# A change to a kernel

A Trainium2 kernel in Tile. Each change is traced through the code before it is run; then its result is given, and at the end why.

## The inputs

From the reference program:

~~~python
D_MODEL = 1024
BATCH = 1
SEQ = 1024
DEPTH = 1
RET_HEADS = 4
RET_DK = 128
RET_DV = 256
RET_CHUNK = 128
SWA_HEADS = 8
SWA_KV_HEADS = 2
SWA_DH = 64
WINDOW = 128
D_FF = 4 * D_MODEL
EPS = 1e-6
RET_QK = RET_HEADS * RET_DK
RET_V = RET_HEADS * RET_DV
SWA_Q = SWA_HEADS * SWA_DH
SWA_KV = SWA_KV_HEADS * SWA_DH
IN_SPLITS = (RET_QK, RET_QK, RET_V, RET_V, SWA_Q, SWA_KV, SWA_KV, D_MODEL, D_MODEL)
D_IN = sum(IN_SPLITS)
SPLIT_IDX = tuple(int(i) for i in np.cumsum(IN_SPLITS)[:-1])
MIX_WIDTH = D_MODEL
POOL_WIDTH = MIX_WIDTH // 2
POOL_WINDOWS = (2, 4, 8, 16)
N_POOL_GROUPS = len(POOL_WINDOWS)
POOL_GROUP_WIDTH = POOL_WIDTH // N_POOL_GROUPS
ATTN_WIDTH = MIX_WIDTH - POOL_WIDTH
HEAD_DIM = 64
N_HEADS = ATTN_WIDTH // HEAD_DIM
IN_WIDTH = POOL_WIDTH + 3 * ATTN_WIDTH + N_HEADS
D_FF_2 = 4 * D_MODEL
BLOCK_Q = 128
LN_EPS = 1e-5
NEG_INF = -1e30
ALPHA = float((2.0 * DEPTH) ** 0.25)
BETA = float((8.0 * DEPTH) ** -0.25)
_drawn_inputs = setup_inputs
def setup_inputs(seed=0):
    out = dict(first_inputs(seed))
    for name, value in second_inputs(seed + 1).items():
        if name != "x":
            out[name + "_2"] = value
    return out
def setup_inputs(seed=0):
    import zlib
    import numpy as np
    out = dict(_drawn_inputs(seed))
    spreads = {}
    factors = {'post_mix_norm': 3.557,
     'pre_mlp_norm': 4.133,
     'post_mlp_norm': 4.521,
     'b_f_2': 4.328,
     'pool_scale_2': 3.191,
     'ln2_b_2': 2.667}
    for name, (base, spread) in spreads.items():
        noise = np.random.default_rng([zlib.crc32(name.encode()), seed]).standard_normal(out[name].shape)
        drawn = base * np.exp(spread * noise) if base else spread * noise
        out[name] = __import__('jax').numpy.asarray(drawn.astype(out[name].dtype))
    for name, factor in factors.items():
        out[name] = (out[name] * factor).astype(out[name].dtype)
    return out
~~~

## The kernel

This version passes the check below. Parts that the changes do not touch are left out, as marked.

~~~python
from contextlib import ExitStack
import numpy as np
import concourse.bass as bass
import concourse.tile as tile
from concourse import mybir
from concourse._compat import with_exitstack
F32 = mybir.dt.float32
R32 = mybir.dt.float32r
BF16 = mybir.dt.bfloat16
AF = mybir.ActivationFunctionType
ALU = mybir.AluOpType
T = 1024
D = 1024
EPS = 1e-6
LN_EPS = 1e-5
ALPHA = float(2.0 ** 0.25)
# ... lines 17 to 20 left out
BIG = 3.0e38
class Act:
    def __init__(self, pool, nk, tag, name):
        self.pool, self.nk, self.tag, self.name = pool, nk, tag, name
        self.t = {}
    def tile(self, part, th, kp):
        key = (part, th, kp)
        if key not in self.t:
            self.t[key] = self.pool.tile(
                [128, 2, 512], R32, tag=self.tag, name=f"{self.name}{part}{th}{kp}")
        return self.t[key]
    def rhs(self, part, k, th):
        return self.tile(part, th, k // 2)[:, k % 2, :]
    def lhs(self, part, k, t):
        return self.tile(part, t // 4, k // 2)[:, k % 2, (t % 4) * 128:(t % 4 + 1) * 128]
@with_exitstack
def body(ctx, tc, I, out, cfg):
    nc = tc.nc
    pool = lambda name, **kw: ctx.enter_context(tc.tile_pool(name=name, **kw))
    cp = pool("const", bufs=1)
    sp = pool("sb", bufs=1)
    pp = pool("ps", bufs=1, space=bass.MemoryType.PSUM)
    dp = pool("dr", bufs=1, space=bass.MemoryType.DRAM)
    B = cfg
    def big(tag, dt=F32, name="big", shape=(128, 1024)):
        return sp.tile(list(shape), dt, tag=tag, name=name, bufs=B[tag])
    def half(tag="e", dt=F32, name="half", shape=(128, 512)):
        return sp.tile(list(shape), dt, tag=tag, name=name, bufs=B[tag])
    def small(w=8, name="small"):
        return sp.tile([128, w], F32, tag="s", name=name, bufs=B["s"])
    def psum(tag, shape=(128, 512)):
        return pp.tile(list(shape), F32, tag=tag, name="ps_" + tag, bufs=B["ps" + tag])
    act = nc.scalar.activation
    tt = nc.vector.tensor_tensor
    stt = nc.vector.scalar_tensor_tensor
    ptt = nc.gpsimd.tensor_tensor
    dma = nc.sync.dma_start
    def copy(out, in_, scale=1.0):
        act(out, in_, AF.Copy, scale=scale)
    def load(src, n=1024, name="raw", tag="raw"):
        t = sp.tile([128, 1040 if tag == "raw" else 1024], F32, tag=tag, name=name, bufs=B[tag])
        dma(out=t[:, :n], in_=src)
        return t
    def split(dst_h, dst_l, src):
        copy(dst_h, src)
        tt(dst_l, src, dst_h.bitcast(F32), ALU.subtract)
    def weights(src, n=1024, tag="w"):
        raw = load(src, n)
        wd = 1040 if tag == "w" else 1024
        h = sp.tile([128, wd], R32, tag=tag, name="wh", bufs=B[tag])
        l = sp.tile([128, wd], R32, tag=tag, name="wl", bufs=B[tag])
# ... lines 72 to 101 stand in the diff
    upper = cp.tile([128, 128], F32, name="upper")
    vec = cp.tile([128, 128], F32, name="vec")
    junk = cp.tile([128, 512], BF16, name="junk")
    dma(out=vec, in_=I["vec"])
    NV = {}
    o = 0
    for nm, w in VEC:
        NV[nm] = vec[:, o:o + w]
        o += w
    mhalf = NV["mhalf"]
    hT = Act(sp, 8, "a", "hT")
    hT.pool = type("P", (), {"tile": lambda self, s, d, tag, name: sp.tile(s, d, tag=tag, name=name, bufs=B[tag])})()
# ... lines 114 to 122 stand in the diff
                g = NV["g_pre"][:, k:k + 1]
# ... lines 124 to 150 stand in the diff
    def ths(th):
        return slice(th * 512, (th + 1) * 512)
    def stack_q(dst):
        def ev(th, ps, scaled=True):
            q = half("e", name="q32")
            H = half("e", R32, name="qH")
            L = half("e", R32, name="qL")
            if scaled:
                tt(q, ps, Rbc[:, ths(th)], ALU.mult)
            else:
                copy(q, ps)
            split(H, L, q)
            for i in range(2):
                s = slice(i * 64, (i + 1) * 64)
                dma(out=dst[i][0:64, ths(th)].bitcast(F32), in_=H[s].bitcast(F32))
                dma(out=dst[i][64:128, ths(th)].bitcast(F32), in_=L[s].bitcast(F32))
        return ev
    def stack_k(dst_h, dst_l):
        def ev(th, ps, scaled=True):
            q = half("e", name="k32")
            H = half("e", R32, name="kH")
            L = half("e", R32, name="kL")
            if scaled:
                tt(q, ps, Rbc[:, ths(th)], ALU.mult)
            else:
                copy(q, ps)
            split(H, L, q)
            for i in range(2):
                s = slice(i * 64, (i + 1) * 64)
                for o in (0, 64):
# ... lines 181 to 239 stand in the diff
    ms_d = [dp.tile([128, T], F32, name=f"ms{m}") for m in range(8)]
    def gate(src, m, dst):
        def ev(th, ps):
# ... lines 243 to 256 stand in the diff
    nc.vector.tensor_scalar(nsink, NV["sinks"], -1.0, None, ALU.mult)
    wA = I["w_in_a"]
    kh = [big("a", R32, "kh") for _ in range(2)]
    kl = [big("a", R32, "kl") for _ in range(2)]
    VVs = [big("a", R32, "VV", (128, 8, 128)) for _ in range(2)]
    ev_k = stack_k(kh, kl)
# ... lines 263 to 266 left out
    def ev_v(th, ps):
        v = half("e", name="v32")
        tt(v, ps, Rbc[:, ths(th)], ALU.mult)
        pt = psum("x", (128, 4, 128))
        for j in range(4):
            nc.tensor.transpose(pt[:, j, :], v[:, j * 128:(j + 1) * 128], ident)
        for g in range(2):
            V = VVs[g][:, 4 * th:4 * th + 4, :]
            split(V[:, :, 0:64], V[:, :, 64:128], pt[:, :, g * 64:(g + 1) * 64])
    for th in range(2):
        unit_half(wk, hT, th, 8, 0, ev_k)
        unit_half(wv, hT, th, 8, 0, ev_v)
    def q_units(g):
        qs = [big("a", R32, "qs") for _ in range(4)]
# ... lines 281 to 297 stand in the diff
        z = load(zs_d[m], name="zs", tag="t")
        act(z[:, :1024], z[:, :1024], AF.Sigmoid)
        def ev(th, ps):
            y = half("e", name="ys")
            tt(y, ps, z[:, ths(th)], ALU.mult)
            dma(out=ms_d[m][:, ths(th)], in_=y)
        for th in range(2):
# ... lines 305 to 327 stand in the diff
            pt = psum("x", (128, 4, 128))
            ps = psum("x", (128, 4, 128))
            for j in range(4):
                c = slice((4 * gq + j) * 128, (4 * gq + j + 1) * 128)
                nc.tensor.transpose(pt[:, j, :], kT[:, c], ident)
            for j in range(4):
                c = slice((4 * gq + j) * 128, (4 * gq + j + 1) * 128)
                nc.tensor.matmul(ps[:, j, :], lhsT=kT[:, c], rhs=qT[:, c], start=True, stop=True)
            kd.append(half("pt", name="kd", shape=(128, 4, 128)))
            copy(kd[-1], pt, scale=NV["ret_kd"][:, h:h + 1])
# ... lines 338 to 354 stand in the diff
                else:
                    nc.vector.tensor_copy(s2, kv)
                s = s2
            st = small(8, "bn")
            mv = small(8, "mv")
            nc.vector.bn_stats(st[:, 0:6], o)
            nc.vector.bn_aggr(mv[:, 0:2], st[:, 0:6])
            tt(mv[:, 2:3], mv[:, 1:2], NV["ret_eps"][:, h:h + 1], ALU.add)
            rsqrt(mv[:, 3:4], mv[:, 2:3])
# ... lines 364 to 379 stand in the diff
        act(z[:, :1024], z[:, :1024], AF.Sigmoid)
        ys = load(ms_d[m], name="ysl", tag="t")
        def ev(th, ps):
            y = half("e", name="yr")
            tt(y, ps, z[:, ths(th)], ALU.mult)
            ptt(y, y, ys[:, ths(th)], ALU.add)
            split(mT.rhs(0, m, th), mT.rhs(1, m, th), y)
        unit_a(I["w_ret_out"][m], retT, ev)
    def out_rows(wsrc):
        return [weights(wsrc[k * 128:(k + 1) * 128, :], tag="t" if k < 3 else "a") for k in range(8)]
    def natural(a, ws, t, ks):
        res = []
        for hf in range(2):
            ps = psum("m")
            mm3(ps, [([a.lhs(0, k, t), a.lhs(1, k, t)], [p[:, ths(hf)] for p in w])
                     for k, w in zip(ks, ws)])
            res.append(ps)
        return res
# ... lines 398 to 403 left out
    def to_act(a, t, halves_of):
        th, o = t // 4, (t % 4) * 128
        for kp in range(4):
            pt = psum("x", (128, 2, 256))
            for kk in range(2):
                for j in range(2):
                    k = 2 * kp + kk
                    nc.tensor.transpose(pt[:, kk, j * 128:(j + 1) * 128],
                                        halves_of[j][k // 4][:, (k % 4) * 128:(k % 4 + 1) * 128], ident)
            split(a.tile(0, th, kp)[:, :, o:o + 256], a.tile(1, th, kp)[:, :, o:o + 256], pt)
    def gain(name):
        t = big("gain", name=name)
        dma(out=t, in_=I[name].partition_broadcast(128))
        return t
    x1_d = [dp.tile([128, D], F32, name=f"x1{t}") for t in range(8)]
    x2_d = [dp.tile([128, D], F32, name=f"x2{t}") for t in range(8)]
    ws = out_rows(I["w_out"])
    g1, g2 = gain("post_mix_norm"), gain("pre_mlp_norm")
    h2T = new_act(8, "h2T")
# ... lines 423 to 436 stand in the diff
        rs = mean_rsqrt(q, EPS)
# ... lines 438 to 447 stand in the diff
            def ev_of(k):
                def ev(th, ps):
                    rl = half("e", name="relu")
                    act(rl, ps, AF.Relu)
                    H, L = uT.rhs(0, k, th), uT.rhs(1, k, th)
                    act(H, rl, AF.Square)
# ... lines 454 to 456 left out
            if g == 0:
                wu = [weights(w_up[k]) for k in range(3)]
                for th in range(2):
                    for k in range(3):
                        unit_half(wu[k], a, th, 8, 0, ev_of(k))
                unit_a(w_up[3], a, ev_of(3))
            else:
                for k in range(4):
                    unit_a(w_up[4 * g + k], a, ev_of(k))
# ... lines 466 to 471 stand in the diff
                    for hf in range(2):
                        tt(acc[t][:, ths(hf)], ps[hf], acc[t][:, ths(hf)], ALU.add)
                if g == 7:
                    final(t, acc[t])
    def first1(t, ps):
        acc = big("a", name="acc")
        for hf in range(2):
            copy(acc[:, ths(hf)], ps[hf])
        return acc
    x2T = new_act(8, "x2T")
    pend = []
# ... lines 483 to 500 stand in the diff
        def ev(t, ps):
# ... lines 502 to 508 stand in the diff
        bp = half("h", name="lsb", shape=(128, 4, 64))
        y, mn, s, z = (ap[:, i, :] for i in range(4))
        q, pre = bp[:, 0, :], bp[:, 1, :]
        f = F.rearrange("p t h -> p (t h)")
        stt(y, f, -1.0, f, ALU.mult, ALU.max)
        act(y, y, AF.Exp, scale=-1.0)
# ... lines 515 to 527 left out
        ones = half("e", name="ones2", shape=(128, 128))
        nc.vector.memset(ones, 1.0)
        ps = psum("x")
        nc.tensor.matmul(ps[:, :64], lhsT=upper, rhs=mn, start=True, stop=False)
        nc.tensor.matmul(ps[:, :64], lhsT=ones, rhs=pre, start=False, stop=True)
        copy(y, ps[:, :64], scale=-8.0)
        ps2 = psum("x")
        nc.tensor.transpose(ps2[:64, :128], y, ident)
        row = half("h", name="crow_sb", shape=(128, 128))
# ... lines 537 to 552 stand in the diff
        split(pw[:, 0, :], pw[:, 1, :], raw[:, :128])
        u = big("t", name="u")
        unit_a(wA2[8 + g], x2T, lambda th, ps: copy(u[:, ths(th)], ps))
        win = 2 << g
        src = u
        for i in range(g + 1):
# ... lines 559 to 568 stand in the diff
            split(H, L, src[:, ths(th)])
            ps = psum("m")
            mm3(ps, [([pw[:, i, :] for i in range(2)], [H, L])])
# ... lines 572 to 657 stand in the diff
            nc.vector.bn_stats(st[:, 6 * hf:6 * hf + 6], zs[hf])
        mv = small(8, "lmv")
        nc.vector.bn_aggr(mv[:, 0:2], st[:, 0:12].rearrange("p (c s) -> p c s", s=6))
        nc.vector.tensor_scalar(mv[:, 2:3], mv[:, 1:2], LN_EPS, None, ALU.add)
        rsqrt(mv[:, 3:4], mv[:, 2:3])
        for hf in range(2):
            z = zs[hf]
# ... lines 665 to 690 stand in the diff
        for hf in range(2):
            stt(acc[:, ths(hf)], xr[:, ths(hf)], ALPHA, ps[hf], ALU.mult, ALU.add)
        return acc
    gb = []
    def final2(t, acc):
        if t == 0:
            gb.append(gain("ln2_g_2"))
            gb.append(gain("ln2_b_2"))
# ... lines 699 to 704 stand in the diff
def _pack_a(w):
    K, N = w.shape
    return np.ascontiguousarray(
        w.reshape(K // 128, 128, N // 128, 128).transpose(2, 1, 0, 3).reshape(N // 128, 128, K))
def _pack_b(w):
# ... lines 710 to 735 left out
def host_arrays(inp):
# ... lines 737 to 751 left out
    vg = []
# ... lines 753 to 792 left out
    I = {n: nc.dram_tensor(f"in_{n}_dram", a.shape, F32, kind="ExternalInput").ap() for n, a in arrays.items()}
# ... lines 794 to 803 left out
~~~

## The check

Each version is built for the chip and then run in the instruction-level simulator with its race detector on. The run must end, and the outputs must be finite and agree with the reference within bounds. A version can fail by a data race, a semaphore race, a deadlock, NaN or inf, wrong values, a read of memory that it has not written, or a refusal by the build. The simulator fills memory that was never written with NaN and refuses most reads of bytes that still belong to an earlier tile. Tile gives a tile its slot at its first write; tiles of one tag take their slots in the order in which the code first writes them, while other ready work may be reordered; a deadlock over slots is found when the kernel is built.

## Change 1, to the kernel above

~~~diff
--- before.py
+++ after.py
@@ -72,30 +72,60 @@
         split(h[:, :n], l[:, :n], raw[:, :n])
         return h, l
     PASSES = ((0, 0), (0, 1), (1, 0))
-    def mm3(ps, terms):
+    def mm3_steps(ps, terms):
         n = 3 * len(terms)
         i = 0
         for L, R in terms:
             for a, b in PASSES:
                 nc.tensor.matmul(ps, lhsT=L[a], rhs=R[b], start=i == 0, stop=i == n - 1)
                 i += 1
-    def unit_half(w, a, th, nk, off, evict):
+            yield 3
+    def run(steps):
+        for _ in steps:
+            pass
+    def mm3(ps, terms):
+        run(mm3_steps(ps, terms))
+    def half_steps(w, a, th, nk, off, evict):
         ps = psum("m")
-        mm3(ps, [([p[:, off + k * 128:off + (k + 1) * 128] for p in w],
-                  [a.rhs(0, k, th), a.rhs(1, k, th)]) for k in range(nk)])
+        yield from mm3_steps(ps, [([p[:, off + k * 128:off + (k + 1) * 128] for p in w],
+                                   [a.rhs(0, k, th), a.rhs(1, k, th)]) for k in range(nk)])
         evict(th, ps)
-    def unit_a(src, a, evict, nk=8):
+    def unit_half(*args):
+        run(half_steps(*args))
+    def a_steps(src, a, evict, nk=8):
         w = weights(src, nk * 128)
         for th in range(2):
-            unit_half(w, a, th, nk, 0, evict)
-    def unit_b(srcs, a, evict, n):
+            yield from half_steps(w, a, th, nk, 0, evict)
+    def unit_a(*args):
+        run(a_steps(*args))
+    def b_steps(srcs, a, evict, n):
         ws = [weights(s, 4 * n) for s in srcs]
         for t in range(8):
             ps = psum("m")
-            mm3(ps[:, :n], [([a.lhs(0, k, t), a.lhs(1, k, t)],
-                             [p[:, (k % 4) * n:(k % 4 + 1) * n] for p in ws[k // 4]])
-                            for k in range(8)])
+            yield from mm3_steps(ps[:, :n], [([a.lhs(0, k, t), a.lhs(1, k, t)],
+                                              [p[:, (k % 4) * n:(k % 4 + 1) * n] for p in ws[k // 4]])
+                                             for k in range(8)])
             evict(t, ps)
+    def unit_b(*args):
+        run(b_steps(*args))
+    class Filler:
+        def __init__(self):
+            self.q = []
+            self.credit = 0.0
+        def add(self, *steps):
+            self.q.extend(steps)
+        def __call__(self, n):
+            self.credit += n
+            while self.credit > 0 and self.q:
+                try:
+                    self.credit -= next(self.q[0])
+                except StopIteration:
+                    self.q.pop(0)
+            if not self.q:
+                self.credit = 0.0
+        def drain(self):
+            self(1 << 30)
+    fill = Filler()
     def rsqrt(dst, src):
         ptt(dst, src, mhalf[:, 0:1].to_broadcast(list(dst.shape)), ALU.pow)
     ident = cp.tile([128, 128], F32, name="ident")
@@ -114,9 +144,10 @@
     APOOL = hT.pool
     def new_act(nk, name):
         return Act(APOOL, nk, "a", name)
+    ssq = [big("a", name="ssq", shape=(128, 2, 512)) for _ in range(2)]
     def load_xT(th):
         for kp in range(4):
-            raw = load(I["xT"][th, kp], name="xTraw")
+            raw = load(I["xT"][th, kp], name="xTraw", tag="a")
             h, l = hT.tile(0, th, kp), hT.tile(1, th, kp)
             for j in range(2):
                 k = 2 * kp + j
@@ -124,27 +155,33 @@
                 s = raw[:, j * 512:(j + 1) * 512]
                 copy(h[:, j, :], s, scale=g)
                 stt(l[:, j, :], s, g, h[:, j, :].bitcast(F32), ALU.mult, ALU.subtract)
+            S = ssq[th].rearrange("p j t -> p (j t)")
+            if kp == 0:
+                act(S, raw, AF.Square)
+            else:
+                act(raw, raw, AF.Square)
+                ptt(S, S, raw, ALU.add)
     r = cp.tile([128, 8], F32, name="r")
-    ss = small(16, "ss")
     Rbc = big("gain", name="Rbc")
     def sumsq(dst, src_halves):
         for i, s in enumerate(src_halves):
             act(junk, s, AF.Square, accum_out=dst[:, i:i + 1])
     def load_r():
-        for t in range(8):
-            raw = load(I["x"][t * 128:(t + 1) * 128, :], name="xraw")
-            sumsq(ss[:, 2 * t:2 * t + 2], [raw[:, 0:512], raw[:, 512:1024]])
-        ms = small()
-        s2 = ss.rearrange("p (t h) -> p t h", h=2)
-        tt(ms, s2[:, :, 0], s2[:, :, 1], ALU.add)
-        nc.vector.tensor_scalar(ms, ms, 1.0 / D, EPS, ALU.mult, ALU.add)
-        rsqrt(r, ms)
         ones = half("e", name="ones", shape=(128, 128))
         nc.vector.memset(ones, 1.0)
         for th in range(2):
+            S = ssq[th]
+            tt(S[:, 0, :], S[:, 0, :], S[:, 1, :], ALU.add)
             ps = psum("x")
             for j in range(4):
-                dg = half("e", name="dg", shape=(128, 128))
+                nc.tensor.matmul(ps[:, j:j + 1], lhsT=S[:, 0, j * 128:(j + 1) * 128], rhs=ones[:, 0:1],
+                                 start=True, stop=True)
+            rt = r[:, 4 * th:4 * th + 4]
+            nc.vector.tensor_scalar(rt, ps[:, 0:4], 1.0 / D, EPS, ALU.mult, ALU.add)
+            rsqrt(rt, rt)
+            ps = psum("x")
+            for j in range(4):
+                dg = half("h", name="dg", shape=(128, 128))
                 nc.vector.tensor_scalar(dg, ident, r[:, 4 * th + j:4 * th + j + 1], None, ALU.mult)
                 nc.tensor.matmul(ps[:, j * 128:(j + 1) * 128], lhsT=ones, rhs=dg, start=True, stop=True)
             copy(Rbc[:, th * 512:(th + 1) * 512], ps)
@@ -181,59 +218,58 @@
                     dma(out=dst_h[i][o:o + 64, ths(th)].bitcast(F32), in_=H[s].bitcast(F32))
                     dma(out=dst_l[i][o:o + 64, ths(th)].bitcast(F32), in_=L[s].bitcast(F32))
         return ev
-    swa_d = [[dp.tile([128, T], F32, name=f"swa{p}{k}") for k in range(4)] for p in range(2)]
-    def store_heads(dst, o2, heads, cols):
+    swa_d = [[dp.tile([256, T], F32, name=f"swa{p}{g}") for g in range(2)] for p in range(2)]
+    def store_heads(dst, o2, cols):
         for p in range(2):
-            for j, hd in enumerate(heads):
-                dma(out=dst[p][hd // 2][(hd % 2) * 64:(hd % 2 + 1) * 64, cols],
-                    in_=o2[p * 64:(p + 1) * 64, j, :])
-    def swa_attention(g, qs, kh, kl, VV):
-        bias = big("gain", name="bias")
-        dma(out=bias, in_=I["swa_bias"][g])
+            dma(out=dst[p][:, cols].rearrange("(h d) i -> d h i", d=64), in_=o2[p * 64:(p + 1) * 64])
+    def swa_scores(g, n, bias, qs, kh, kl):
+        W = 256 if n else 128
+        j0 = (n - 1) * 128 if n else 0
         b3 = bias.rearrange("p (r j) -> p r j", r=4)
-        for n in range(8):
-            W = 256 if n else 128
-            j0 = (n - 1) * 128 if n else 0
-            p = big("t", name="p", shape=(128, 4, 256))
-            st = small(16, "st")
-            for rr in range(2):
-                ps = psum("x")
-                for j in range(2):
-                    q = qs[2 * rr + j][:, n * 128:(n + 1) * 128]
-                    o = ps[:, j * 256:j * 256 + W]
-                    nc.tensor.matmul(o, lhsT=q, rhs=kh[:, j0:j0 + W], start=True, stop=False)
-                    nc.tensor.matmul(o, lhsT=q, rhs=kl[:, j0:j0 + W], start=False, stop=True)
-                    h = 2 * rr + j
-                    nc.vector.tensor_tensor_reduce(
-                        out=p[:, h, :W], in0=o, in1=b3[:, h, 256 - W:], scale=-0.125,
-                        scalar=nsink[:, 4 * g + h:4 * g + h + 1], op0=ALU.add, op1=ALU.min,
-                        accum_out=st[:, h:h + 1])
+        p = big("t", name="p", shape=(128, 4, 256))
+        st = small(16, "st")
+        for rr in range(2):
+            ps = psum("x")
+            for j in range(2):
+                q = qs[2 * rr + j][:, n * 128:(n + 1) * 128]
+                o = ps[:, j * 256:j * 256 + W]
+                nc.tensor.matmul(o, lhsT=q, rhs=kh[:, j0:j0 + W], start=True, stop=False)
+                nc.tensor.matmul(o, lhsT=q, rhs=kl[:, j0:j0 + W], start=False, stop=True)
+                h = 2 * rr + j
+                nc.vector.tensor_tensor_reduce(
+                    out=p[:, h, :W], in0=o, in1=b3[:, h, 256 - W:], scale=-0.125,
+                    scalar=nsink[:, 4 * g + h:4 * g + h + 1], op0=ALU.add, op1=ALU.min,
+                    accum_out=st[:, h:h + 1])
+        for h in range(4):
+            act(p[:, h, :W], p[:, h, :W], AF.Exp, bias=st[:, h:h + 1], scale=-1.0,
+                accum_out=st[:, 4 + h:5 + h])
+        es = small(8, "es")
+        tt(es[:, 0:4], st[:, 0:4], nsink[:, 4 * g:4 * g + 4], ALU.subtract)
+        act(es[:, 0:4], es[:, 0:4], AF.Exp)
+        tt(es[:, 0:4], es[:, 0:4], st[:, 4:8], ALU.add)
+        nc.vector.reciprocal(es[:, 4:8], es[:, 0:4])
+        for h in range(4):
+            nc.vector.tensor_scalar(p[:, h, :W], p[:, h, :W], es[:, 4 + h:5 + h], None, ALU.mult)
+        return p, j0, W // 128
+    def swa_values(g, n, VV, p, j0, nb):
+        pts = []
+        for b in range(nb):
+            pt = psum("x")
             for h in range(4):
-                act(p[:, h, :W], p[:, h, :W], AF.Exp, bias=st[:, h:h + 1], scale=-1.0,
-                    accum_out=st[:, 4 + h:5 + h])
-            es = small(8, "es")
-            tt(es[:, 0:4], st[:, 0:4], nsink[:, 4 * g:4 * g + 4], ALU.subtract)
-            act(es[:, 0:4], es[:, 0:4], AF.Exp)
-            tt(es[:, 0:4], es[:, 0:4], st[:, 4:8], ALU.add)
-            nc.vector.reciprocal(es[:, 4:8], es[:, 0:4])
-            ptt(p[:, :, :W], p[:, :, :W],
-                es[:, 4:8].rearrange("p (h o) -> p h o", o=1).to_broadcast([128, 4, W]), ALU.mult)
-            nb = W // 128
-            o2 = psum("x")
-            i = 0
-            for b in range(nb):
-                pt = psum("x")
-                for h in range(4):
-                    nc.tensor.transpose(pt[:, h * 128:(h + 1) * 128], p[:, h, b * 128:(b + 1) * 128], ident)
-                H = half("pt", R32, name="PTh")
-                L = half("pt", R32, name="PTl")
-                split(H, L, pt)
-                v = VV[:, j0 // 128 + b, :]
-                nc.tensor.matmul(o2, lhsT=v, rhs=H, start=b == 0, stop=False)
-                nc.tensor.matmul(o2, lhsT=v, rhs=L, start=False, stop=b == nb - 1)
-            os = half("pt", name="os", shape=(128, 4, 128))
-            copy(os.rearrange("p r i -> p (r i)"), o2)
-            store_heads(swa_d, os, range(4 * g, 4 * g + 4), slice(n * 128, (n + 1) * 128))
+                nc.tensor.transpose(pt[:, h * 128:(h + 1) * 128], p[:, h, b * 128:(b + 1) * 128], ident)
+            H = half("pt", R32, name="PTh")
+            L = half("pt", R32, name="PTl")
+            split(H, L, pt)
+            pts.append((H, L))
+            fill(SC)
+        o2 = psum("x")
+        for b, (H, L) in enumerate(pts):
+            v = VV[:, j0 // 128 + b, :]
+            nc.tensor.matmul(o2, lhsT=v, rhs=H, start=b == 0, stop=False)
+            nc.tensor.matmul(o2, lhsT=v, rhs=L, start=False, stop=b == nb - 1)
+        os = half("pt", name="os", shape=(128, 4, 128))
+        copy(os.rearrange("p r i -> p (r i)"), o2)
+        store_heads([swa_d[p][g] for p in range(2)], os, slice(n * 128, (n + 1) * 128))
     nsink = cp.tile([128, 8], F32, name="nsink")
     zr_d = [dp.tile([128, T], F32, name=f"zr{m}") for m in range(8)]
     zs_d = [dp.tile([128, T], F32, name=f"zs{m}") for m in range(8)]
@@ -243,14 +279,40 @@
             z = half("e", name="z")
             tt(z, ps, Rbc[:, ths(th)], ALU.mult)
             dma(out=dst[m][:, ths(th)], in_=z)
-        unit_a(src, hT, ev)
-    def act_from_dram(a, k, tiles):
-        raws = [load(t, name="rel") for t in tiles]
-        s = raws[0][:, :1024]
-        if len(raws) == 2:
-            tt(s, s, raws[1][:, :1024], ALU.add)
+        return a_steps(src, hT, ev)
+    def act_from_dram(a, k, summands, tag="e"):
         for th in range(2):
-            split(a.rhs(0, k, th), a.rhs(1, k, th), s[:, ths(th)])
+            ts = []
+            for tiles in summands:
+                t = half(tag, name="rel")
+                o = 0
+                for x in tiles:
+                    n = x.shape[0]
+                    dma(out=t[o:o + n, :], in_=x[:, ths(th)])
+                    o += n
+                ts.append(t)
+            if len(ts) == 2:
+                tt(ts[0], ts[0], ts[1], ALU.add)
+            split(a.rhs(0, k, th), a.rhs(1, k, th), ts[0])
+    def head_qk(h):
+        qT = big("t", name="qT")
+        kT = big("t", name="kT")
+        for i, dst in enumerate((qT, kT)):
+            unit_a(wA[14 + 2 * h + i], hT,
+                   lambda th, ps: tt(dst[:, ths(th)], ps, Rbc[:, ths(th)], ALU.mult))
+        return qT, kT
+    def head_vg(h):
+        v = [big("t", name="v", shape=(128, 4, 256)) for _ in range(2)]
+        sg = [big("t", name="sg", shape=(128, 4, 256)) for _ in range(2)]
+        def ev_v(t, ps):
+            copy(v[t // 4][:, t % 4, :], ps[:, :256], scale=r[:, t:t + 1])
+        def ev_g(t, ps):
+            s = half("h", name="sig", shape=(128, 256))
+            act(s, ps[:, :256], AF.Sigmoid, scale=r[:, t:t + 1])
+            stt(sg[t // 4][:, t % 4, :], ps[:, :256], r[:, t:t + 1], s, ALU.mult, ALU.mult)
+        unit_b(I["w_in_b"][2 * h], hT, ev_v, 256)
+        unit_b(I["w_in_b"][2 * h + 1], hT, ev_g, 256)
+        return v, sg
     load_xT(0)
     dma(out=ident, in_=I["ident"])
     dma(out=upper, in_=I["upper"])
@@ -281,17 +343,46 @@
         for j in range(2):
             unit_a(wA[2 + 2 * g + j], hT, stack_q(qs[2 * j:2 * j + 2]))
         return qs
-    qs = q_units(0)
-    swa_attention(0, qs, kh[0], kl[0], VVs[0])
-    qs = q_units(1)
-    for m in range(4):
-        gate(wA[6 + m], m, zs_d)
-    swa_attention(1, qs, kh[1], kl[1], VVs[1])
-    for m in range(4, 8):
-        gate(wA[6 + m], m, zs_d)
+    def q_steps(g, qs):
+        for j in range(2):
+            yield from a_steps(wA[2 + 2 * g + j], hT, stack_q(qs[2 * j:2 * j + 2]))
+    def new_qs():
+        return [big("a", R32, "qs") for _ in range(4)]
+    qs = [new_qs(), None]
+    run(q_steps(0, qs[0]))
+    def swa_bias(g):
+        bias = big("gain", name="bias")
+        dma(out=bias, in_=I["swa_bias"][g])
+        return bias
+    items = [(g, n) for g in range(2) for n in range(8)]
+    bias = [swa_bias(0), None]
+    state = {}
+    def scores(i):
+        if i >= len(items):
+            return
+        g, n = items[i]
+        if bias[g] is None:
+            bias[g] = swa_bias(g)
+        state[i] = swa_scores(g, n, bias[g], qs[g], kh[g], kl[g])
+    scores(0)
+    qs[1] = new_qs()
+    fill.add(q_steps(1, qs[1]), *[gate(wA[6 + m], m, zs_d) for m in range(8)])
+    fill(18)
+    scores(1)
     swaT = new_act(4, "swaT")
-    for k in range(4):
-        act_from_dram(swaT, k, [swa_d[0][k], swa_d[1][k]])
+    def load_swa(g):
+        for k in range(2):
+            act_from_dram(swaT, 2 * g + k, [[swa_d[p][g][k * 128:(k + 1) * 128, :]] for p in range(2)])
+    for i, (g, n) in enumerate(items):
+        fill(SA)
+        scores(i + 2)
+        fill(SB)
+        swa_values(g, n, VVs[g], *state.pop(i))
+        if i == 10:
+            load_swa(0)
+    load_swa(1)
+    fill.drain()
+    qk0 = head_qk(0)
     for m in range(8):
         if m % 2 == 0:
             w = weights(I["w_swa_out"][m // 2])
@@ -305,23 +396,6 @@
             unit_half(w, swaT, th, 4, (m % 2) * 512, ev)
     retT = new_act(8, "retT")
     gamma = 1.0 - np.exp2(-5.0 - np.arange(RET_H))
-    def head_proj(h):
-        qT = big("t", name="qT")
-        kT = big("t", name="kT")
-        for i, dst in enumerate((qT, kT)):
-            unit_a(wA[14 + 2 * h + i], hT,
-                   lambda th, ps: tt(dst[:, ths(th)], ps, Rbc[:, ths(th)], ALU.mult))
-        v = [big("t", name="v", shape=(128, 4, 256)) for _ in range(2)]
-        sg = [big("t", name="sg", shape=(128, 4, 256)) for _ in range(2)]
-        def ev_v(t, ps):
-            copy(v[t // 4][:, t % 4, :], ps[:, :256], scale=r[:, t:t + 1])
-        def ev_g(t, ps):
-            s = half("h", name="sig", shape=(128, 256))
-            act(s, ps[:, :256], AF.Sigmoid, scale=r[:, t:t + 1])
-            stt(sg[t // 4][:, t % 4, :], ps[:, :256], r[:, t:t + 1], s, ALU.mult, ALU.mult)
-        unit_b(I["w_in_b"][2 * h], hT, ev_v, 256)
-        unit_b(I["w_in_b"][2 * h + 1], hT, ev_g, 256)
-        return qT, kT, v, sg
     def retention(h, qT, kT, v, sg):
         AT, kd = [], []
         for gq in range(2):
@@ -338,17 +412,27 @@
             AT.append(half("pt", name="AT", shape=(128, 4, 128)))
             stt(AT[-1], ps, NV["ret_w"][:, h:h + 1],
                 upper.rearrange("p (o i) -> p o i", o=1).to_broadcast([128, 4, 128]), ALU.mult, ALU.mult)
+        fill(RP)
         s = None
+        ys = {}
+        def finish(n):
+            pt = psum("x")[:, :256]
+            for j in range(2):
+                nc.tensor.transpose(pt[:, j * 128:(j + 1) * 128], ys[n][:, j * 128:(j + 1) * 128], ident)
+            H, L = (retT.tile(p, n // 4, h)[:, :, (n % 4) * 128:(n % 4 + 1) * 128] for p in range(2))
+            split(H, L, pt.rearrange("p (k i) -> p k i", k=2))
         for n in range(8):
             c = slice(n * 128, (n + 1) * 128)
             vn = v[n // 4][:, n % 4, :]
+            if n < 7:
+                kv = psum("x")[:, :256]
+                nc.tensor.matmul(kv, lhsT=kd[n // 4][:, n % 4, :], rhs=vn, start=True, stop=True)
             o = psum("x")[:, :256]
             nc.tensor.matmul(o, lhsT=AT[n // 4][:, n % 4, :], rhs=vn, start=True, stop=n == 0)
+            fill(RC)
             if n:
                 nc.tensor.matmul(o, lhsT=qT[:, c], rhs=s, start=False, stop=True)
             if n < 7:
-                kv = psum("x")[:, :256]
-                nc.tensor.matmul(kv, lhsT=kd[n // 4][:, n % 4, :], rhs=vn, start=True, stop=True)
                 s2 = half("h", name="state", shape=(128, 256))
                 if n:
                     stt(s2, s, float(gamma[h] ** 128), kv, ALU.mult, ALU.add)
@@ -364,16 +448,18 @@
             y = half("h", name="ret_y", shape=(128, 256))
             stt(y, o, mv[:, 0:1], sg[n // 4][:, n % 4, :], ALU.subtract, ALU.mult)
             copy(y, y, scale=mv[:, 3:4])
-            pt = psum("x")[:, :256]
-            for j in range(2):
-                nc.tensor.transpose(pt[:, j * 128:(j + 1) * 128], y[:, j * 128:(j + 1) * 128], ident)
-            H, L = (retT.tile(p, n // 4, h)[:, :, (n % 4) * 128:(n % 4 + 1) * 128] for p in range(2))
-            split(H, L, pt.rearrange("p (k i) -> p k i", k=2))
+            ys[n] = y
+            fill(RC)
+            if n:
+                finish(n - 1)
+        fill(RC)
+        finish(7)
     for h in range(RET_H):
-        hp = head_proj(h)
-        retention(h, *hp)
-        for m in (2 * h, 2 * h + 1):
-            gate(wA[22 + m], m, zr_d)
+        qk = head_qk(h) if h else qk0
+        vg = head_vg(h)
+        fill.add(*[gate(wA[22 + m], m, zr_d) for m in (2 * h, 2 * h + 1)])
+        retention(h, *qk, *vg)
+        fill.drain()
     mT = new_act(8, "mT")
     for m in range(8):
         z = load(zr_d[m], name="zr", tag="t")
@@ -423,14 +509,16 @@
     prev = []
     for t in range(8):
         ps = natural(mT, ws, t, range(8))
-        xr = load(I["x"][t * 128:(t + 1) * 128, :], name="xres")
+        if t in (3, 5, 7):
+            to_act(h2T, t - 3, prev[t - 3:t - 1])
+        xr = load(I["x"][t * 128:(t + 1) * 128, :], name="xres", tag="t")
         q = small()
         sumsq(q, ps)
         rs = mean_rsqrt(q, EPS)
         xs = [half("e" if t % 2 else "pt", name="x1") for _ in range(2)]
         for hf in range(2):
             stt(xs[hf], ps[hf], rs, g1[:, ths(hf)], ALU.mult, ALU.mult)
-            ptt(xs[hf], xs[hf], xr[:, ths(hf)], ALU.add)
+            (ptt if t < 6 else tt)(xs[hf], xs[hf], xr[:, ths(hf)], ALU.add)
             dma(out=x1_d[t][:, ths(hf)], in_=xs[hf])
         q = small()
         sumsq(q, xs)
@@ -438,10 +526,8 @@
         for hf in range(2):
             stt(xs[hf], xs[hf], rs, g2[:, ths(hf)], ALU.mult, ALU.mult)
         prev.append(xs)
-        if len(prev) == 2:
-            to_act(h2T, t - 1, prev)
-            prev = []
-    def mlp(a, w_up, w_dn, first, final):
+    to_act(h2T, 6, prev[6:8])
+    def mlp(a, w_up, w_dn, first, final, late=lambda t: None):
         acc = [None] * 8
         for g in range(8):
             uT = new_act(4, "uT")
@@ -466,6 +552,8 @@
             ws = [weights(w_dn[(4 * g + k) * 128:(4 * g + k + 1) * 128, :], tag="t" if k < 3 else "w") for k in range(4)]
             for t in range(8):
                 ps = natural(uT, ws, t, range(4))
+                if g == 7:
+                    late(t)
                 if g == 0:
                     acc[t] = first(t, ps)
                 else:
@@ -483,18 +571,21 @@
     def final1(t, acc):
         if t == 0:
             pend.append(gain("post_mlp_norm"))
-        xr = load(x1_d[t], name="x1r")
+        xr = load(x1_d[t], name="x1r", tag="t")
         hv = [acc[:, ths(0)], acc[:, ths(1)]]
         q = small()
         sumsq(q, hv)
         rs = mean_rsqrt(q, EPS)
         stt(acc, acc, rs, pend[0], ALU.mult, ALU.mult)
-        ptt(acc, acc, xr[:, :1024], ALU.add)
+        (ptt if t < 6 else tt)(acc, acc, xr[:, :1024], ALU.add)
         dma(out=x2_d[t], in_=acc)
         pend.append(hv)
-        if t % 2:
-            to_act(x2T, t - 1, pend[-2:])
-    mlp(h2T, I["w_up"], I["w_down"], first1, final1)
+        if t == 7:
+            to_act(x2T, 6, pend[7:9])
+    def late1(t):
+        if t in (3, 5, 7):
+            to_act(x2T, t - 3, pend[t - 2:t])
+    mlp(h2T, I["w_up"], I["w_down"], first1, final1, late1)
     VV = [[big("a", R32, "VV2", (128, 2, 4, 128)) for _ in range(4)] for _ in range(2)]
     F = cp.tile([128, 8, 8], F32, name="F")
     def unit_v(b):
@@ -502,7 +593,7 @@
             V = VV[b][t // 2][:, t % 2]
             split(V[:, :, 0:64], V[:, :, 64:128], ps[:, 0:256].rearrange("p (h d) -> p h d", h=4))
             tt(F[:, t, 4 * b:4 * b + 4], ps[:, 256:260], NV["b_f"][:, 4 * b:4 * b + 4], ALU.add)
-        unit_b(I["w_in2_b"][b], x2T, ev, 260)
+        return b_steps(I["w_in2_b"][b], x2T, ev, 260)
     crow_d = dp.tile([64, 128], F32, name="crow")
     def decay_sums():
         ap = half("h", name="lsa", shape=(128, 4, 64))
@@ -537,16 +628,12 @@
         copy(row[:64, :], ps2[:64, :128])
         dma(out=crow_d, in_=row[:64, :])
     wA2 = I["w_in2_a"]
-    def qk_pair(m):
-        qs = [big("a", R32, "qs2") for _ in range(2)]
-        kh = [big("a", R32, "kh2") for _ in range(2)]
-        kl = [big("a", R32, "kl2") for _ in range(2)]
+    def qk_steps(m, qs, kh, kl):
         eq, ek = stack_q(qs), stack_k(kh, kl)
-        unit_a(wA2[2 * m], x2T, lambda th, ps: eq(th, ps, False))
-        unit_a(wA2[2 * m + 1], x2T, lambda th, ps: ek(th, ps, False))
-        return qs, kh, kl
+        yield from a_steps(wA2[2 * m], x2T, lambda th, ps: eq(th, ps, False))
+        yield from a_steps(wA2[2 * m + 1], x2T, lambda th, ps: ek(th, ps, False))
     pool_d = [dp.tile([128, T], F32, name=f"pool{g}") for g in range(4)]
-    att_d = [[dp.tile([128, T], F32, name=f"att{p}{k}") for k in range(4)] for p in range(2)]
+    att_d = [[dp.tile([64, T], F32, name=f"att{p}{h}") for h in range(8)] for p in range(2)]
     def pool_unit(g):
         raw = load(I["pool_w"][g], 128)
         pw = half("h", R32, name="poolw", shape=(128, 2, 128))
@@ -559,10 +646,12 @@
             st = 1 << i
             dst = big("t", name="win")
             ptt(dst[:, st:], src[:, st:], src[:, :T - st], ALU.add)
-            nc.vector.tensor_copy(dst[:, :st], src[:, :st])
+            nc.gpsimd.tensor_copy(dst[:, :st], src[:, :st])
             src = dst
         tt(src[:, :16], src[:, :16], NV["pool_fix"][:, 16 * g:16 * g + 16], ALU.mult)
         stt(src, src, 1.0 / win, u, ALU.mult, ALU.subtract)
+        return src, pw
+    def pool_mix(g, src, pw):
         for th in range(2):
             H = half("e", R32, name="dh")
             L = half("e", R32, name="dl")
@@ -572,86 +661,140 @@
             o = half("e", name="po")
             copy(o, ps, scale=NV["pool_scale"][:, g:g + 1])
             dma(out=pool_d[g][:, ths(th)], in_=o)
-    cmask = [None, None]
-    def att_head(h, q, kh, kl):
+    def att_bias(h):
         cb = big("gain", name="cb", shape=(128, 8, 128))
         dma(out=cb, in_=crow_d.rearrange("(t h) j -> h t j", h=8)[h].partition_broadcast(128))
-        cbf = cb.rearrange("p t j -> p (t j)")
-        if cmask[0] is None:
-            idr = cp.tile([128, 128], R32, name="identr")
-            copy(idr, ident)
-            mr = cp.tile([128, 128], R32, name="maskr")
-            raw = load(I["causal"], 128)
-            copy(mr, raw[:, :128])
-            cmask[0], cmask[1] = idr, mr
-        for a in range(4):
-            ps_ = []
-            st = small(16, "st2")
-            for ii in range(2):
-                i = 2 * a + ii
-                W = (i + 1) * 128
-                p = big("t", name="p2")
-                qi = q[:, i * 128:(i + 1) * 128]
-                prev = BIG
-                for c0 in range(0, W, 512):
-                    cw = min(512, W - c0)
-                    s = psum("x")
-                    diag = c0 + cw == W
-                    nc.tensor.matmul(s[:, :cw], lhsT=qi, rhs=kh[:, c0:c0 + cw], start=True, stop=False)
-                    nc.tensor.matmul(s[:, :cw], lhsT=qi, rhs=kl[:, c0:c0 + cw], start=False, stop=not diag)
-                    if diag:
-                        nc.tensor.matmul(s[:, cw - 128:cw], lhsT=cmask[0], rhs=cmask[1], start=False, stop=True)
-                    nm = st[:, 4 * ii + c0 // 512:4 * ii + c0 // 512 + 1]
-                    nc.vector.tensor_tensor_reduce(
-                        out=p[:, c0:c0 + cw], in0=s[:, :cw], in1=cbf[:, c0:c0 + cw], scale=-0.125,
-                        scalar=prev, op0=ALU.add, op1=ALU.min, accum_out=nm)
-                    prev = nm
-                act(p[:, :W], p[:, :W], AF.Exp, bias=prev, scale=-1.0, accum_out=st[:, 8 + ii:9 + ii])
-                ps_.append(p)
-            nc.vector.reciprocal(st[:, 10:12], st[:, 8:10])
-            for ii in range(2):
-                W = (2 * a + ii + 1) * 128
-                ptt(ps_[ii][:, :W], ps_[ii][:, :W], st[:, 10 + ii:11 + ii].to_broadcast([128, W]), ALU.mult)
-            o2 = psum("x")
-            for jp in range(a + 1):
-                blocks = [(0, 0), (0, 1), (1, 0), (1, 1)] if jp < a else [(0, 0), (0, 1), (1, 1)]
-                pt = psum("x")
-                for s_, (jj, ii) in enumerate(blocks):
-                    j = 2 * jp + jj
-                    nc.tensor.transpose(pt[:, s_ * 128:(s_ + 1) * 128], ps_[ii][:, j * 128:(j + 1) * 128], ident)
-                n = len(blocks) * 128
-                H = half("pt", R32, name="PTh2")
-                L = half("pt", R32, name="PTl2")
-                split(H[:, :n], L[:, :n], pt[:, :n])
-                for jj in range(2):
-                    j = 2 * jp + jj
-                    v = VV[h // 4][j // 2][:, j % 2, h % 4, :]
-                    oc = o2[:, 0:256] if (jp < a or jj == 0) else o2[:, 128:256]
-                    pc = slice(jj * 256, min(jj * 256 + 256, n))
-                    for P_ in (H, L):
-                        nc.tensor.matmul(oc, lhsT=v, rhs=P_[:, pc], start=j == 0 and P_ is H,
-                                         stop=j == 2 * a + 1 and P_ is L)
-            os = half("pt", name="os2", shape=(128, 1, 256))
-            copy(os[:, 0, :], o2[:, :256])
-            store_heads(att_d, os, [h], slice(a * 256, (a + 1) * 256))
-    unit_v(0)
-    unit_v(1)
+        return cb.rearrange("p t j -> p (t j)")
+    def att_scores(a, cb, q, kh, kl):
+        ps_ = []
+        st = small(16, "st2")
+        for ii in range(2):
+            i = 2 * a + ii
+            W = (i + 1) * 128
+            p = big("t", name="p2")
+            qi = q[:, i * 128:(i + 1) * 128]
+            prev = BIG
+            for c0 in range(0, W, 512):
+                cw = min(512, W - c0)
+                s = psum("x")
+                diag = c0 + cw == W
+                nc.tensor.matmul(s[:, :cw], lhsT=qi, rhs=kh[:, c0:c0 + cw], start=True, stop=False)
+                nc.tensor.matmul(s[:, :cw], lhsT=qi, rhs=kl[:, c0:c0 + cw], start=False, stop=not diag)
+                if diag:
+                    nc.tensor.matmul(s[:, cw - 128:cw], lhsT=identr, rhs=maskr, start=False, stop=True)
+                nm = st[:, 4 * ii + c0 // 512:4 * ii + c0 // 512 + 1]
+                nc.vector.tensor_tensor_reduce(
+                    out=p[:, c0:c0 + cw], in0=s[:, :cw], in1=cb[:, c0:c0 + cw], scale=-0.125,
+                    scalar=prev, op0=ALU.add, op1=ALU.min, accum_out=nm)
+                prev = nm
+            act(p[:, :W], p[:, :W], AF.Exp, bias=prev, scale=-1.0, accum_out=st[:, 8 + ii:9 + ii])
+            ps_.append(p)
+        nc.vector.reciprocal(st[:, 10:12], st[:, 8:10])
+        for ii in range(2):
+            W = (2 * a + ii + 1) * 128
+            nc.vector.tensor_scalar(ps_[ii][:, :W], ps_[ii][:, :W], st[:, 10 + ii:11 + ii], None, ALU.mult)
+        return ps_
+    def att_values(h, a, ps_):
+        o2 = psum("x")
+        def pv(jp, n, H, L):
+            for jj in range(2):
+                j = 2 * jp + jj
+                v = VV[h // 4][j // 2][:, j % 2, h % 4, :]
+                oc = o2[:, 0:256] if (jp < a or jj == 0) else o2[:, 128:256]
+                pc = slice(jj * 256, min(jj * 256 + 256, n))
+                for P_ in (H, L):
+                    nc.tensor.matmul(oc, lhsT=v, rhs=P_[:, pc], start=j == 0 and P_ is H,
+                                     stop=j == 2 * a + 1 and P_ is L)
+        pend = None
+        for jp in range(a + 1):
+            blocks = [(0, 0), (0, 1), (1, 0), (1, 1)] if jp < a else [(0, 0), (0, 1), (1, 1)]
+            pt = psum("x")
+            for s_, (jj, ii) in enumerate(blocks):
+                j = 2 * jp + jj
+                nc.tensor.transpose(pt[:, s_ * 128:(s_ + 1) * 128], ps_[ii][:, j * 128:(j + 1) * 128], ident)
+            n = len(blocks) * 128
+            H = half("pt", R32, name="PTh2")
+            L = half("pt", R32, name="PTl2")
+            split(H[:, :n], L[:, :n], pt[:, :n])
+            fill(FB[h // 2])
+            if pend:
+                pv(*pend)
+            pend = (jp, n, H, L)
+        fill(FA[h // 2])
+        pv(*pend)
+        os = half("pt", name="os2", shape=(128, 1, 256))
+        copy(os[:, 0, :], o2[:, :256])
+        store_heads([att_d[p][h] for p in range(2)], os, slice(a * 256, (a + 1) * 256))
+    identr = cp.tile([128, 128], R32, name="identr")
+    copy(identr, ident)
+    maskr = cp.tile([128, 128], R32, name="maskr")
+    raw = load(I["causal"], 128)
+    copy(maskr, raw[:, :128])
+    def new_qk():
+        return tuple([big("a", R32, nm) for _ in range(2)] for nm in ("qs2", "kh2", "kl2"))
+    run(unit_v(0))
+    u0 = pool_unit(0)
+    u3 = pool_unit(3)
+    run(unit_v(1))
     decay_sums()
-    nxt = qk_pair(0)
-    extra = {0: [0], 1: [], 2: [], 3: [1, 2, 3]}
-    for m in range(4):
-        qs, kh, kl = nxt
-        for i in range(2):
-            att_head(2 * m + i, qs[i], kh[i], kl[i])
-        if m < 3:
-            nxt = qk_pair(m + 1)
-        for g in extra[m]:
-            pool_unit(g)
+    pool_mix(0, *u0)
+    u2 = pool_unit(2)
+    pool_mix(3, *u3)
+    u1 = pool_unit(1)
+    pool_mix(2, *u2)
+    qk = [new_qk()]
+    run(qk_steps(0, *qk[0]))
+    pool_mix(1, *u1)
     catT = new_act(8, "catT")
-    for k in range(4):
-        act_from_dram(catT, k, [pool_d[k]])
-    for k in range(4):
-        act_from_dram(catT, 4 + k, [att_d[0][k], att_d[1][k]])
+    part = []
+    rows2 = {}
+    def out_row(wsrc, k, tag):
+        return weights(wsrc[k * 128:(k + 1) * 128, :], tag=tag)
+    def part_steps():
+        for k in range(NP):
+            act_from_dram(catT, k, [[pool_d[k]]])
+        ws = [out_row(I["w_out_2"], k, "w") for k in range(NP)]
+        for t in range(8):
+            xr = load(x2_d[t], name="x2r")
+            part.append(big("a", name="part"))
+            for hf in range(2):
+                ps = psum("m")
+                yield from mm3_steps(ps, [([catT.lhs(0, k, t), catT.lhs(1, k, t)],
+                                           [p[:, ths(hf)] for p in ws[k]]) for k in range(NP)])
+                stt(part[t][:, ths(hf)], xr[:, ths(hf)], ALPHA, ps, ALU.mult, ALU.add)
+    def att_load(k):
+        act_from_dram(catT, 4 + k, [att_d[p][2 * k:2 * k + 2] for p in range(2)])
+    items = [(m, i, a) for m in range(4) for i in range(2) for a in AORD]
+    state = {}
+    cbs = {}
+    def scores(n):
+        if n >= len(items):
+            return
+        m, i, a = items[n]
+        h = 2 * m + i
+        if h not in cbs:
+            cbs[h] = att_bias(h)
+        qs, kh, kl = qk[m]
+        state[n] = att_scores(a, cbs[h], qs[i], kh[i], kl[i])
+    scores(0)
+    scores(1)
+    for n, (m, i, a) in enumerate(items):
+        if n % 8 == 0:
+            if m < 3:
+                qk.append(new_qk())
+                fill.add(qk_steps(m + 1, *qk[m + 1]))
+            if m == 3:
+                fill.add(part_steps())
+                att_load(0)
+                att_load(1)
+        if n == 27:
+            att_load(2)
+        fill(FA[m])
+        scores(n + 2)
+        fill(FA[m])
+        att_values(2 * m + i, a, state.pop(n))
+    att_load(3)
+    fill.drain()
     def layer_norm(zs, g, b, full=None):
         st = small(16, "lst")
         for hf in range(2):
@@ -665,26 +808,27 @@
             nc.vector.tensor_scalar(z, z, mv[:, 0:1], mv[:, 3:4], ALU.subtract, ALU.mult)
             ptt(z, z, g[:, ths(hf)], ALU.mult)
             ptt(z, z, b[:, ths(hf)], ALU.add)
-    ws = out_rows(I["w_out_2"])
+    for k in range(NP, 4):
+        act_from_dram(catT, k, [[pool_d[k]]])
+    ws = [out_row(I["w_out_2"], k, "t" if 4 <= k < 7 else "a") for k in range(NP, 8)]
     lg, lb = gain("ln1_g_2"), gain("ln1_b_2")
     x3T = new_act(8, "x3T")
     accs = []
     prev = []
     for t in range(8):
-        ps = natural(catT, ws, t, range(8))
-        xr = load(x2_d[t], name="x2r")
+        ps = natural(catT, ws, t, range(NP, 8))
+        if t in (3, 5, 7):
+            to_act(x3T, t - 3, prev[t - 3:t - 1])
         zs = [half("e" if t % 2 else "pt", name="z1") for _ in range(2)]
         for hf in range(2):
-            stt(zs[hf], xr[:, ths(hf)], ALPHA, ps[hf], ALU.mult, ALU.add)
+            tt(zs[hf], ps[hf], part[t][:, ths(hf)], ALU.add)
         layer_norm(zs, lg, lb)
         x3 = dp.tile([128, D], F32, name=f"x3{t}")
         for hf in range(2):
             dma(out=x3[:, ths(hf)], in_=zs[hf])
         accs.append(x3)
         prev.append(zs)
-        if len(prev) == 2:
-            to_act(x3T, t - 1, prev)
-            prev = []
+    to_act(x3T, 6, prev[6:8])
     def first2(t, ps):
         acc = big("a", name="acc2")
         xr = load(accs[t], name="x3r")
@@ -699,6 +843,12 @@
         layer_norm([acc[:, ths(0)], acc[:, ths(1)]], *gb)
         dma(out=out[t * 128:(t + 1) * 128, :], in_=acc)
     mlp(x3T, I["w_mlp1"], I["w_mlp2"], first2, final2)
+AORD = (3, 2, 1, 0)
+NP = 3
+FA = (2.2, 2.2, 2.2, 3.2)
+FB = FA
+SA, SB, SC = 8, 6, 8
+RP, RC = 12, 4.5
 VEC = [("g_pre", 8), ("sinks", 8), ("b_f", 8), ("pool_scale", 4), ("ret_w", 4), ("ret_kd", 4),
        ("ret_eps", 4), ("mhalf", 1), ("pool_fix", 64)]
 CFG = {"a": 32, "t": 7, "e": 4, "pt": 4, "h": 4, "raw": 2, "w": 6, "gain": 2, "s": 20, "psm": 4, "psx": 4}
~~~

### Trace

Step 1. Hunks in order, without judgement.
- Matmul units become generators that yield 3 per term; `Filler` spends credit on them.
- `load_xT`/`load_r`: `ssq` and `xTraw` on tag `a`, sums of squares by matmul in psum `x`, `dg` moved to tag `h`.
- SWA: `swa_d` regrouped as [256, T], `store_heads` as one 3-D DMA for each `p`, scores and values split, scores two items ahead, `fill` between.
- `gate` returns steps; `act_from_dram` loads halves on `e`; `head_qk`/`head_vg` split.
- Retention: `finish(n - 1)` delayed, `kv` matmul moved earlier, gates as filler.
- `to_act` delayed in the out-projection, in MLP 1 (`late1`) and in the last projection; `xr` moved to tag `t` in the first two.
- Second block: `pool_unit`/`pool_mix` split, `att_d` per head, `qk_steps` as filler, scores two items ahead, `part` sums, constants `FA`, `FB`, `AORD`, `NP`.

Step 2. `ssq`. At `kp == 0`, `act(S, raw, AF.Square)` writes all 1024 columns of S; later trips add by `ptt`. In `load_r` each token block is contracted over partitions by `rhs=ones[:, 0:1]` into `ps[:, j:j + 1]`. Four single matmuls with start=True share one bank. Does the second destroy the first? The Trainium skill's PSUM page states that first_mm clears bits, not data, over the bank; nothing accumulates here, so the four columns survive. `raw` is squared in place only after `copy` and `stt` read it. The call of `load_xT(1)` is not among the printed lines, so its place before `load_r` cannot be confirmed.

Step 3. Layout of `swa_d`. The destination `"(h d) i -> d h i"` is [64, 4, 128], and `o2[p * 64:(p + 1) * 64]` is [64, 4, 128]. Head h of group g lands in rows 64h; `load_swa` reads rows k*128 into tile 2g+k, the same features as before. For `att_d`, [64, 1, 256] meets [64, 1, 256], and `att_d[p][2 * k:2 * k + 2]` stacks at o=0 and o=64. The indices agree.

Step 4. Is `qs[1]` written before the first score of group 1? `scores(8)` is called at i=6, after `fill(SA)`. `q_steps(1, ...)` is 2 units × 2 halves × 24 = 96 matmuls. Credit by then: 18, plus 8+6+8 = 22 at i=0, plus 5 × 30, plus 8 = 198. Since 198 exceeds 96, both evictions of both units precede `scores(8)` in code order.

Slots of `a`: hT 16, kh/kl/VVs 6, qs[0] 4, qs[1] 4 = 30. At i=10, `load_swa(0)` adds 4 after qs[0] has died at `scores(7)` (i=5). It fits 32.

Step 5. Other SWA and retention slots. `pt`: two blocks give H, L twice = 4; `os` comes after the matmuls that read them. `t`: three score tiles at most. Gain: Rbc and one bias; bias[1] is first written at `scores(8)`, after the last read of bias[0]. In retention, `pt` holds kd 2 and AT 2; `h` holds s, s2 and ys[n-1], then s2, ys[n-1] and y, 3 of 4. `t` holds qk 2, v 2, sg 2 = 6 of 7. The last head has hT 16 plus retT 16 = 32. No excess appears.

Step 6. Delayed `to_act`. At t=3, `prev[0:2]` belongs to tokens 0 and 1; t=5 takes 2:4, t=7 takes 4:6, and the end takes 6:8. In `late1`, `pend[0]` is the gain, so t=3 takes `pend[1:3]`, the accumulators of t=0 and 1; the end takes 7:9. The `pt` and `e` pairs stay at 4 or fewer. At the first call, mT's first half is already read, so `a` needs 8+10+8 = 26.

Step 7. Pool units. `pool_mix` comes after later work, so pw of groups 0 and 3 sit in `h` during `decay_sums`, with ap and bp making 4. `row` is first written after the transpose that last reads ap, so one slot can be freed. Lines 515 to 527 are left out and cannot be checked for another `h` tile.

Step 8. `a` in the second attention: x2T 16, VV 8, qk[0] 6 = 30, and qk[m+1] would add 6. The two `qs2` of qk[1] make 32. `kh2`/`kl2` are first written at the first eviction of the second unit, after 72 matmuls. Credit must be counted.

Step 9. Credit for m=0. Filler is empty and credit is 0 at n=0, since the last `fill.drain()` ended with `self.credit = 0.0`. Per item the fills are `fill(FA[m])`, `scores(n + 2)`, `fill(FA[m])`, then a+1 times `fill(FB[h // 2])` and one `fill(FA[h // 2])`: a+4 fills of 2.2. With `AORD = (3, 2, 1, 0)` one head takes 7+6+5+4 = 22 fills, 48.4. The two heads take 96.8, just above the 96 matmuls of `qk_steps`.

The 72nd matmul is passed inside the values of n=5 (credit 72.6), after `scores(7)` has made the last read of qk[0]. So the four new tiles find six freed slots, and `a` does not deadlock.

Step 10. Is qk[1] complete when it is first read? The total of 96.8 is reached only at the end of n=7, yet `scores(n + 2)` runs ahead. At n=6 it is `scores(8)`, item (m=1, i=0, a=3). Fills before it: 22 for n=0..3, 7 for n=4, 6 for n=5, and one at n=6 = 36, credit 79.2. The generator has issued 27 yields, 81 matmuls: both halves of the q unit (48), the first half of the k unit (72), and three terms of its second half.

`evict(th, ps)` for th=1 runs only on the call after the 32nd yield, once credit passes 96. So `ek(1, ps)` has not been traced, and `dst_h[i][o:o + 64, ths(1)]`, columns 512 to 1023 of kh and kl, have no writer yet in code order.

Step 11. What `scores(8)` reads. For a=3, ii=0: i=6, W=896. At c0=512, cw=384, the lines `rhs=kh[:, c0:c0 + cw]` and `rhs=kl[:, c0:c0 + cw]` read columns 512 to 895. For ii=1, W=1024 reads through 1023. q is safe: its second half was evicted after 48. Could Tile move the later DMA ahead of these matmuls? Dependencies follow code order, so the later write becomes a write after the read. The tile has its slot from the th=0 writes; its upper columns hold what an earlier `a` tile left or nothing. The read is certain on every schedule. `scores(9)` at n=7 repeats it with a=2: i=5, W=768, columns 512 to 767.

Step 12. Remaining places, briefly. Score tiles `p2` reach 6 of 7 `t` slots, and cb needs at most 2 gain slots. For m=1 the same shortage occurs at n=14. `part_steps` is finished by `fill.drain()` before `part` is read.

Step 13. Weighing. The SWA lookahead has ample credit (198 against 96), but the attention lookahead has 79.2 where 96 is needed. A build deadlock over slots was not found in the printed lines. The forecast is a read of kh and kl columns not yet written under their own tile, met at `scores(8)`.

Verdict before the run: it reads memory that it has not written, or goes out of bounds (chance of passing: 4 in 100).

### Result

The version read memory that it had not written, or went out of bounds.

~~~text
RuntimeError: Attempt to read data for sbuf tensor kh2_12972 (id: 1320) accessed memory that's potentially conflicting with
  - kh2_12730 (line 46, id: 1283)
~~~

## Trying a fix

Steps 10 and 11 found this: the read of kh2_12972 (id 1320) is `scores(8)` reaching columns whose bytes still belong to kh2_12730 (id 1283, line 46), likely qk[0]'s. Every `scores(n + 2)` crossing to a new m, at n=6, 14 and 22, must follow the end of `qk_steps`.

~~~diff
--- before.py
+++ after.py
@@ -788,4 +788,6 @@
                 att_load(0)
                 att_load(1)
+        if n % 8 == 6 and m < 3:
+            fill.drain()
         if n == 27:
             att_load(2)
~~~

The drain issues the last 15 matmuls and the second-half eviction before `scores(8)`, and likewise before `scores(16)` and `scores(24)`. It comes after `scores(7)`, so the new `a` tiles still find freed slots and no slot is added. With m=3, counting VV[1], half of qk[3], catT and `part` gives 31 of 32 slots. The main risk is a fault in the later code, hidden until now; passing is likely. Chance of passing: 85 in 100.

The patched version passed the check.

The run confirms that finishing the queue before `scores(8)`, `scores(16)` and `scores(24)` satisfies the simulator; no chip ran it. It cures the fault. "the last 15 matmuls" is false: `fill.drain()` stands before n=6's `fill(FA[m])`, so 35 fills (77.0) leave 18. The fills after the drain at n=6 and n=7 find no filler, an overlap given up, likewise at n=14 and n=22.

## Why change 1 failed

In code order a key tile's last `evict(th, ps)` must come before the first score that reads its upper columns. The rule under the check decides it: the simulator refuses most reads of bytes that still belong to an earlier tile, and the read of `kh` by these matmuls is one of them. Before the change `nxt = qk_pair(m + 1)` ran both units to their end before `att_head` was called for that pair.

A chip would be harmed too (not run): the code orders the second-half write after those reads, so scores for head 2 (items 8 and 9) would use stale keys, with no error to show it. Head 3 is first scored at n=10, after the 96.8 reached at the end of n=7 has run the last `evict`; heads 4 and 6 meet the same shortage at n=14 and n=22.

The trace in hindsight. Steps 9 to 11 decided it, and their counts hold on a recount. So do 41 fills (90.2) before `scores(9)` and the 198 of the attention windows in step 4, which the patched version leaves resting on its constants.

Step 2 left the place of `load_xT(1)` open and step 7 left the `h` tiles in left-out lines open; the patched version keeps both passages, so those doubts close for the simulator. The deadlock doubt over `a` also closes: the failing version was built and ran to the read. The second shortage, at n=14, is real in the arithmetic (the queue empties and credit resets, so the same count starts again); the patched version drains the queue there and at n=22 too.

To carry over. When a producer becomes credit-paced filler and its consumer runs ahead by two items, compare the credit at each consumer's trace point with the producer's cost up to the last write that this consumer reads, including the extra step that runs that eviction. A total that suffices by the end of the loop proves nothing for the lookahead.
